# A change to a kernel

A Trainium2 kernel in Tile. Each change is traced through the code before it is run; then its result is given, and at the end why.

## The inputs

From the reference program:

~~~python
D_MODEL = 1024
BATCH = 1
SEQ = 1024
DEPTH = 1
PLE_DIM = 256
NORM_EPS = 1e-6
S5_WIDTH = 512
S5_GROUP = 16
S5_GROUPS = S5_WIDTH // S5_GROUP
S5_STATE = 64
S5_DT_MIN = 1e-3
S5_DT_MAX = 1e-1
LRU_WIDTH = 1280
LRU_HEADS = 10
LRU_HEAD_DIM = LRU_WIDTH // LRU_HEADS
LRU_C = 8.0
CONV_WIDTH = 4
IN_SPLITS = (
    S5_WIDTH,
    2 * S5_WIDTH,
    2 * S5_WIDTH + LRU_WIDTH,
    2 * S5_WIDTH + 2 * LRU_WIDTH,
    2 * S5_WIDTH + 2 * LRU_WIDTH + D_MODEL,
)
IN_COLS = 2 * S5_WIDTH + 2 * LRU_WIDTH + 2 * D_MODEL
kernel_name = 'hybrid_s5_rglru_gated_parallel'
~~~

The reference program's inputs, by name, type and shape:

~~~text
x: float32 [1, 1024, 1024]
p: float32 [1, 1, 1024, 256]
g_pre: float32 [1, 1024]
w_in: float32 [1, 1024, 5632]
s5_a_re: float32 [1, 32, 64]
s5_a_im: float32 [1, 32, 64]
s5_log_dt: float32 [1, 32]
s5_b_re: float32 [1, 32, 64, 16]
s5_b_im: float32 [1, 32, 64, 16]
s5_c_re: float32 [1, 32, 16, 64]
s5_c_im: float32 [1, 32, 16, 64]
s5_d: float32 [1, 512]
w_glu: float32 [1, 512, 1024]
w_bs: float32 [1, 512, 1024]
conv_w: float32 [1, 4, 1280]
conv_b: float32 [1, 1280]
lru_w_a: float32 [1, 10, 128, 128]
lru_b_a: float32 [1, 1280]
lru_w_x: float32 [1, 10, 128, 128]
lru_b_x: float32 [1, 1280]
lru_lambda: float32 [1, 1280]
w_bl: float32 [1, 1280, 1024]
w_out: float32 [1, 1024, 1024]
g_post: float32 [1, 1024]
w_ple: float32 [1, 256, 1024]
w_ple_gate: float32 [1, 1024, 1024]
~~~

## The kernel

This version passes the check below. Parts that the changes do not touch are left out, as marked.

~~~python
import math
from contextlib import ExitStack
import concourse.bass as bass
import concourse.tile as tile
from concourse import mybir
from concourse._compat import with_exitstack
from concourse.masks import make_identity
F32 = mybir.dt.float32
F32R = mybir.dt.float32r
I32 = mybir.dt.int32
AF = mybir.ActivationFunctionType
ALU = mybir.AluOpType
PSUM = bass.MemoryType.PSUM
DRAM = bass.MemoryType.DRAM
P = 128
NT = 1024
HT = 512
ND = 8
NS = 4
NL = 10
EPS = 1e-6
MAGIC = 12582912.0
# ... lines 23 to 25 left out
TWO_PI = (6.28125, 0.0019340515136718750, 1.2552365660667419e-06, -4.6957524e-10)
CPAR = (("g_pre", 8), ("g_post", 8), ("lam", 10), ("b_a", 10), ("b_x", 10), ("conv_b", 10), ("conv_w", 40))
SPAR = (("a_re", 16), ("a_im", 16), ("log_dt", 16), ("d_skip", 32),
        ("b_re", 256), ("b_im", 256), ("c_re", 256), ("c_im", 256))
PARTS = ("A11", "S2", "A12", "S3", "S1", "A22", "S4")
# ... lines 31 to 33 left out
    def chunk(names):
        first = len(blocks)
        blocks.extend(names)
        return (first, len(names))
    def cut(c):
        for o in range(0, c[1], 4):
            quads.append(("plain", c, o, min(4, c[1] - o)))
    def col(name, m, ks):
        return [(name, k, m) for k in ks]
    def plain(names):
        for o in range(0, len(names), 8):
            cut(chunk(names[o:o + 8]))
    def pairs(name, rows, nk, gates=None, parts=PARTS):
        h = nk // 2
        lo, hi = range(h), range(h, nk)
        c0 = chunk([b for ks in (lo, hi) for r in rows for b in col(name, r[0], ks)])
        c1 = chunk([b for ks in (lo, hi) for r in rows for b in col(name, r[1], ks)])
        for n, part in enumerate(parts):
            quads.append((part, c0, c1, 4))
            if n == 0 and gates is not None:
                plain([("w_a", gates, 0), ("w_x", gates, 0)])
# ... lines 55 to 80 left out
        for _ in range(2):
# ... lines 82 to 84 left out
BLOCKS, QUADS = weight_plan()
class Weights:
    RING = 6
    RAW = 4
    def __init__(self, ctx, tc, src):
        self.nc = tc.nc
        self.src = src
        self.rawp = ctx.enter_context(tc.tile_pool(name="wraw", bufs=self.RAW))
        self.tmp = ctx.enter_context(tc.tile_pool(name="wtmp", bufs=1))
        self.ring = ctx.enter_context(tc.tile_pool(name="wring", bufs=self.RING))
        self.raws = {}
        self.live = [[], []]
# ... lines 97 to 102 left out
    def load(self, c):
        if c[1] == 2:
            t = self.tmp.tile([P, 2 * P], F32, tag="rawg", name=f"wraw{self.loads}")
        else:
            t = self.rawp.tile([P, 8 * P], F32, tag="raw", name=f"wraw{self.loads}")
        self.loads += 1
        self.nc.sync.dma_start(t[:, :c[1] * P], self.src[:, c[0] * P:(c[0] + c[1]) * P])
        return t
    def fetch(self, upto):
        while self.fetched <= min(upto, len(QUADS) - 1):
            q = QUADS[self.fetched]
            need = 2 if q[0] == "A11" else 1 if q[0] == "plain" and q[2] == 0 else 0
            small = need == 1 and q[1][1] == 2
            live = self.live[small] = [i for i in self.live[small] if i >= len(self.done)]
            if need + len(live) > (1 if small else self.RAW):
                return
            if need:
                last = self.fetched + (6 if need == 2 else 1 if q[1][1] > 4 else 0)
                last += need == 2 and self.fetched + 1 < len(QUADS) and QUADS[self.fetched + 1][0] == "plain"
                live += [last] * need
                self.raws[self.fetched] = [self.load(c) for c in q[1:1 + need]]
            elif q[0] == "plain":
                self.raws[self.fetched] = self.raws[self.fetched - 1]
            self.fetched += 1
    def sum(self, upto):
        G = self.nc.gpsimd
        while len(self.ready) <= min(upto, len(QUADS) - 1):
            i = len(self.ready)
            self.fetch(i)
            q = QUADS[i]
            s = self.sums
            def add(name, a, b, op, into=None):
                if into is None:
                    s[name] = self.tmp.tile([P, HT], F32, tag=name, name=f"w{name}_{i}")
                else:
                    s[name] = s[into]
                G.tensor_tensor(s[name], s[a], s[b], op)
            if q[0] == "plain":
                _, c, o, n = q
                self.ready.append((self.raws[i][0][:, o * P:(o + n) * P], n))
                continue
            if q[0] == "A11":
                r0, r1 = self.raws[i]
                s.update(A11=r0[:, :HT], A12=r0[:, HT:], A21=r1[:, :HT], A22=r1[:, HT:])
            elif q[0] == "S2":
                add("S1", "A21", "A22", ALU.add)
                add("S2", "S1", "A11", ALU.subtract)
            elif q[0] == "S3":
                add("S3", "A11", "A21", ALU.subtract, "A21")
            elif q[0] == "S4":
                add("S4", "A12", "S2", ALU.subtract, "S2")
            self.ready.append((s[q[0]], 4))
    def make(self, upto):
        nc = self.nc
        while len(self.done) <= min(upto, len(QUADS) - 1):
            i = len(self.done)
            self.sum(i)
            src, n = self.ready[i]
            t = self.ring.tile([P, 2, 4, P], F32R, tag="q", name=f"wq{i}")
            hi = t[:, 0].rearrange("p b m -> p (b m)")[:, :n * P]
            lo = t[:, 1].rearrange("p b m -> p (b m)")[:, :n * P]
            nc.scalar.activation(hi, src, AF.Copy)
            nc.gpsimd.tensor_tensor(lo, src, hi.bitcast(F32), ALU.subtract)
            self.done.append(t)
    def next(self):
        self.make(self.pos)
        t = self.done[self.pos]
        n = QUADS[self.pos][3]
        self.pos += 1
        return [(t[:, 0, b, :], t[:, 1, b, :]) for b in range(n)]
    def ahead(self, held=1):
        n = self.pos + self.RING - 1 - held
        self.make(n)
        self.fetch(n + 8)
        self.sum(n + 2)
@with_exitstack
# ... lines 179 to 187 left out
):
    nc = tc.nc
    V, S, G, T = nc.vector, nc.scalar, nc.gpsimd, nc.tensor
    const = ctx.enter_context(tc.tile_pool(name="const", bufs=1))
    dram = ctx.enter_context(tc.tile_pool(name="dram", bufs=1, space=DRAM))
    pp = ctx.enter_context(tc.tile_pool(name="pp", bufs=6, space=PSUM))
    px = ctx.enter_context(tc.tile_pool(name="px", bufs=2, space=PSUM))
    W = Weights(ctx, tc, w)
    pages = ctx.enter_context(tc.tile_pool(name="pages", bufs=1))
    page_pool = {i: pages for i in range(14)}
    def page(i, name, dt=F32R):
        return page_pool[i].tile([P, 2 * NT], dt, tag=f"pg{i}", name=name)
    ple_d = dram.tile([ND, P, NT], F32, name="ple_d")
    sgl_d = dram.tile([ND, P, NT], F32, name="sgl_d")
    sgs_d = dram.tile([ND, P, NT], F32, name="sgs_d")
    sil_d = dram.tile([NS, P, NT], F32, name="sil_d")
    ms_d = dram.tile([ND, P, NT], F32, name="ms_d")
    yl_d = dram.tile([NL, P, NT], F32, name="yl_d")
    u_d = dram.tile([NS, 8, 16, 8, P], F32, name="u_d")
    y_d = dram.tile([NS, 8, 16, 8, P], F32, name="y_d")
    def cst(shape, name, value=None, dt=F32):
        t = const.tile(shape, dt, name=name)
        if value is not None:
            V.memset(t, value)
        return t
# ... lines 213 to 226 left out
    HALF = [slice(0, HT), slice(HT, NT)]
    def split(hi, lo, src, eng=None):
        S.activation(hi, src, AF.Copy)
        (eng or V).tensor_tensor(lo, src, hi.bitcast(F32), ALU.subtract)
    def three(ps, wb, xb, start, stop, more=False):
        (wh, wl), (xh, xl) = wb, xb
        T.matmul(ps, wh, xh, start=start, stop=False, skip_group_check=more)
        T.matmul(ps, wh, xl, start=False, stop=False, skip_group_check=more)
        T.matmul(ps, wl, xh, start=False, stop=stop, skip_group_check=more)
    def bank(name):
        return pp.tile([P, HT], F32, tag="pp", name=name)
    bg = []
    def tick():
        for g in list(bg):
            if next(g, bg) is bg:
                bg.remove(g)
    def drain():
        while bg:
            tick()
    def plain(nk, rhs, name, halves=(0, 1), wblocks=None):
        ps = {h: bank(f"ps_{name}_{h}") for h in halves}
        k = 0
        while k < nk:
            if wblocks is None:
                W.ahead()
            for wb in (wblocks or W.next()):
                for h in halves:
                    three(ps[h], wb, rhs(k, h), k == 0, k == nk - 1)
                k += 1
            if wblocks is None:
                tick()
        return ps
    def two(nk, rhs, name, pre=lambda k: None):
        ps = [[bank(f"ps_{name}{t}_{h}") for h in range(2)] for t in range(2)]
        for k0 in range(0, nk, 4):
            wb = W.next()
            if k0 + 4 <= nk:
                wb += W.next()
            n = len(wb) // 2
            for k in range(k0, k0 + n):
                pre(k)
                if k % 2 == 0:
                    W.ahead(2)
                for t in range(2):
                    for h in range(2):
                        three(ps[t][h], wb[t * n + k - k0], rhs(k, h), k == 0, k == nk - 1)
                tick()
        return ps
    def strassen(ops, kh, npr, pool, name, dest, done, early_12=False, post=lambda: None):
        rng = range(npr)
        def run(op, banks, start):
            W.ahead()
            q = W.next()
            for i in rng:
                for k in range(kh):
                    three(banks[i], q[i * kh + k], ops[op](k), start and k == 0, k == kh - 1, not start)
            tick()
        def banks(n):
            return [bank(f"{name}{n}{i}") for i in rng]
        xs = banks("X")
        run("B11", xs, True)
        u2 = pool if isinstance(pool, list) else [
            pool.tile([P, HT], F32, tag=f"u2{i}", name=f"{name}u2{i}", bufs=2 if npr == 1 else 1) for i in rng]
        for i in rng:
            S.activation(u2[i], xs[i], AF.Copy)
        post()
        ys = banks("Y")
        run("T2", ys, True)
        for i in rng:
            V.tensor_tensor(u2[i], u2[i], ys[i], ALU.add)
        post()
        run("B21", xs, False)
        for i in rng:
            done(i, "11", xs[i])
        post()
        mid = [("T3", banks("Z"), "21", "T4"), ("T1", banks("W"), "12", "B22")]
        if early_12:
            mid.reverse()
        c22 = [dest(i, "22") for i in rng]
        for n, (op, bs, _, _) in enumerate(mid):
            run(op, bs, True)
            for i in rng:
                V.tensor_tensor(c22[i], c22[i] if n else u2[i], bs[i], ALU.add)
                if n:
                    done(i, "22", c22[i])
            post()
        for n, (_, bs, which, op) in enumerate(mid):
            run(op, bs, False)
            for i in rng:
                c = dest(i, which)
                c = u2[i] if n and c is None else c
                V.tensor_tensor(c, u2[i], bs[i], ALU.add)
                done(i, which, c)
            post()
# ... lines 321 to 337 left out
    def tok_rstd(pool, ssq, n, name, res, diag=None):
        nch = n // P
        ps = px.tile([P, HT], F32, tag="px", name=f"pst_{name}")
        for c in range(nch):
            T.matmul(ps[:, c:c + 1], ssq[:, c * P:(c + 1) * P], ones[:, 0:1], start=True, stop=True)
        yield
        v = pool.tile([P, 4, ND], F32, tag="rs", name=f"rs_{name}")
        var, r, t, sd = (v[:, i, :nch] for i in range(4))
        V.tensor_scalar(var, ps[:, :nch], 1.0 / (ND * P), EPS, ALU.mult, ALU.add)
        S.activation(sd, var, AF.Sqrt)
        V.reciprocal(r, sd)
        V.tensor_tensor(t, r, r, ALU.mult)
        V.tensor_tensor(t, t, var, ALU.mult)
        V.tensor_scalar(t, t, -0.5, 1.5, ALU.mult, ALU.add)
        V.tensor_tensor(r, r, t, ALU.mult)
        if diag is None:
            diag = pool.tile([P, nch * P], F32, tag="diag", name=f"diag_{name}")
        diag = diag.rearrange("p (c t) -> p c t", c=nch)
        for h in range(n // HT):
            pb = px.tile([P, HT], F32, tag="px", name=f"psb_{name}_{h}")
            for c in range(4):
                cc = 4 * h + c
                (G if h else V).tensor_scalar(diag[:, cc, :], ident, r[:, cc:cc + 1], None, ALU.mult)
            yield
            for c in range(4):
                cc = 4 * h + c
                T.matmul(pb[:, c * P:(c + 1) * P], ones, diag[:, cc, :], start=True, stop=True)
            res.append(pb)
        yield
    def pexp(take, src, n):
# ... lines 368 to 374 left out
        V.tensor_scalar(si, kf, 126.0, 8388608.0, ALU.add, ALU.mult)
        sc = si.bitcast(F32)
        yield
        V.tensor_scalar(q, x0, 1.0 / math.factorial(9), None, ALU.mult)
        for d in range(8, 0, -1):
            V.scalar_tensor_tensor(q, q, 1.0 / math.factorial(d), x0, ALU.add, ALU.mult)
        yield
        V.scalar_tensor_tensor(e, q, 1.0, sc, ALU.add, ALU.mult)
        V.tensor_scalar(e, e, 2.0, None, ALU.mult)
        V.tensor_tensor(m1, q, sc, ALU.mult)
        V.tensor_scalar(q, sc, 0.5, None, ALU.subtract)
        V.tensor_tensor(m1, m1, q, ALU.add)
        V.tensor_scalar(m1, m1, 2.0, None, ALU.mult)
        return e, m1
    def quarter(t):
        return t.rearrange("p (k n) -> p k n", n=HT)
    tc.swap_default_side()
    s5x = ExitStack()
    sk = s5x.enter_context(tc.tile_pool(name="sk", bufs=1))
    pctx = ExitStack()
    pro = pctx.enter_context(tc.tile_pool(name="pro", bufs=1))
    xt = pro.tile([P, ND, NT], F32, name="xt")
    def two_rows(i, name, dt=F32):
        return page(i, name, dt).rearrange("p (k n) -> p k n", k=2)
    sdp = two_rows(9, "sdp")
    ssq = sdp[:, 0]
    pf, p_hi, p_lo = two_rows(12, "pf"), two_rows(3, "p_hi", F32R), two_rows(6, "p_lo", F32R)
    sqs = two_rows(7, "sqs")
    ple_sb = [two_rows(i, f"ple_sb{i}") for i in (4, 5, 13, 8)]
    scratch = page(2, "scratch", F32)
    NPAR = sum(n for _, n in SPAR)
    pt = scratch[:, :NPAR - 512]
    ET = mybir.EngineType
    ctx.enter_context(tc.manual_schedule(engines={ET.PE, ET.DVE, ET.Activation, ET.Pool}))
    cc = sk.tile([P, 3, 256], F32, name="cc")
    bb = sk.tile([P, 2, 256], F32, name="bb")
    dd = sk.tile([16, 32, 16], F32, name="dd")
    r8 = sk.tile([P, 16], F32, name="r8")
    sinp = sk.tile([P, 128], F32, name="sinp")
    cosp = sk.tile([P, 128], F32, name="cosp")
    pw = sk.tile([P, 2, 9, 16], F32, name="pw")
    toep = sk.tile([P, 4, P], F32, name="toep")
    tq64 = sk.tile([P, 84], F32, name="tq64")
    G.memset(toep, 0.0)
    def load_x(ks):
        for k in ks:
            nc.sync.dma_start(xt[:, k, :], x[k * P:(k + 1) * P, :])
    W.fetch(0)
    for k in range(2):
        for h in range(2):
            nc.sync.dma_start(pf[:, k, HALF[h]], p[k * P:(k + 1) * P, HALF[h]])
    nc.sync.dma_start(cp_t, cpar)
    nc.sync.dma_start(pt, spar[:, :NPAR - 512])
    W.fetch(1)
    load_x(range(0, 3))
    W.fetch(2)
    load_x(range(3, 6))
    W.fetch(3)
    load_x(range(6, 8))
    W.fetch(7)
    nc.sync.dma_start(cc[:, :2], spar[:, NPAR - 512:].rearrange("p (r n) -> p r n", r=2))
    W.make(0)
    for k in range(2):
        for h in range(2):
            split(p_hi[:, k, HALF[h]], p_lo[:, k, HALF[h]], pf[:, k, HALF[h]])
    W.make(1)
    def g16(t):
        return t.rearrange("p (i c) -> p i c", i=16)
    pw_r, pw_i = pw[:, 0], pw[:, 1]
    bb_r, bb_i = g16(bb[:, 0]), g16(bb[:, 1])
    def s5_params():
        used = [NPAR - 512]
        def take(n):
            used[0] += n
            assert used[0] <= 2 * NT
            return scratch[:, used[0] - n:used[0]]
        pv = {}
        o = 0
        for nm, n in SPAR[:-2]:
            pv[nm] = pt[:, o:o + n]
            o += n
        ex_in = take(26)
        V.tensor_copy(ex_in[:, 0:16], pv["log_dt"])
        V.scalar_tensor_tensor(ex_in[:, 16:26], cp["lam"], -1.0, cp["lam"], ALU.mult, ALU.min)
        ex1, _ = yield from pexp(take, ex_in, 26)
        dt = ex1[:, 0:16]
        el = ex1[:, 16:26]
        yield
        z, z2, lg = take(10), take(10), take(10)
        V.tensor_scalar(z, el, 2.0, None, ALU.add)
        V.reciprocal(z, z)
        V.tensor_tensor(z, z, el, ALU.mult)
        V.tensor_tensor(z2, z, z, ALU.mult)
        V.tensor_scalar(lg, z2, 1.0 / 19.0, None, ALU.mult)
# ... lines 469 to 479 left out
        V.tensor_scalar(mg_in[:, 16:32], mg_in[:, 0:16], 8.0, None, ALU.mult)
        ex2, em2 = yield from pexp(take, mg_in, 32)
        mag, em1 = ex2[:, 0:16], em2[:, 0:16]
        V.tensor_copy(r8, ex2[:, 16:32])
# ... lines 484 to 495 left out
        S.activation(sn, ph, AF.Sin, scale=0.5)
        S.activation(cs, ph, AF.Sin, scale=-0.5, bias=halfpi)
# ... lines 498 to 533 left out
        V.tensor_tensor(zr, zr, tz, ALU.add)
        V.tensor_tensor(zr, zr, den, ALU.mult)
        yield
        V.tensor_tensor(zi, ni, lr, ALU.mult)
        V.tensor_tensor(tz, nr, li, ALU.mult)
        V.tensor_tensor(zi, zi, tz, ALU.subtract)
        V.tensor_tensor(zi, zi, den, ALU.mult)
        bt = g16(take(256))
        zrb = zr.unsqueeze(2).to_broadcast([P, 16, 16])
        zib = zi.unsqueeze(2).to_broadcast([P, 16, 16])
        yield
        V.tensor_tensor(bb_r, g16(pv["b_re"]), zrb, ALU.mult)
        V.tensor_tensor(bt, g16(pv["b_im"]), zib, ALU.mult)
        V.tensor_tensor(bb_r, bb_r, bt, ALU.subtract)
        yield
        V.tensor_tensor(bb_i, g16(pv["b_im"]), zrb, ALU.mult)
        V.tensor_tensor(bt, g16(pv["b_re"]), zib, ALU.mult)
        V.tensor_tensor(bb_i, bb_i, bt, ALU.add)
        yield
        V.tensor_scalar(cc[:, 2], cc[:, 1], -1.0, None, ALU.mult)
        V.tensor_tensor(
            dd, ident[:16, :16].unsqueeze(1).to_broadcast([16, 32, 16]),
            pv["d_skip"][:16].unsqueeze(2).to_broadcast([16, 32, 16]), ALU.mult)
    prep = s5_params()
    def prep_steps(n):
        for _ in range(n):
            next(prep, None)
    prep_steps(3)
    def square(k):
        S.activation(sqs[:, k % 2] if k else ssq, xt[:, k, :], AF.Square)
        if k == ND - 1:
            for h in range(2):
                V.tensor_tensor(ssq[:, HALF[h]], ssq[:, HALF[h]], sqs[:, k % 2, HALF[h]], ALU.add)
        elif k:
            V.tensor_tensor(ssq, ssq, sqs[:, k % 2], ALU.add)
        if 0 < k < ND - 1:
            prep_steps(1)
    def ple(m, wb):
        ps = plain(2, lambda k, h: (p_hi[:, k, HALF[h]], p_lo[:, k, HALF[h]]), f"ple{m}", wblocks=wb)
        sb = ple_sb[m // 2][:, m % 2]
        for h in range(2):
            S.activation(sb[:, HALF[h]], ps[h], AF.Copy)
        nc.sync.dma_start(ple_d[m], sb)
    rb = []
    stats = tok_rstd(pro, ssq, NT, "pre", rb, sdp[:, 1])
    after = {0: (0,), 1: (1, 2), 2: (3,), 3: (4, 5), 4: (6,), 5: (7,)}
    for m in range(ND):
        if m % 2 == 0:
            wb = W.next()
        if m == ND - 1:
            next(stats)
        ple(m, wb[2 * (m % 2):2 * (m % 2) + 2])
        for k in after.get(m, ()):
            square(k)
        if m in (1, 4):
            W.make(2 + m // 4)
        if m == ND - 2:
            W.make(5)
    for _ in stats:
        pass
    hq = {n: [quarter(page(i0 + j, f"h{n}{j}")) for j in range(2)]
          for n, i0 in (("B11", 0), ("B21", 4), ("B12", 10), ("B22", 12))}
    def hplain(k, h):
        hi, lo = hq[f"B{1 + k // 4}{1 + h}"]
        return hi[:, k % 4, :], lo[:, k % 4, :]
    def h_hi(k):
        for h in range(2):
            xs = xt[:, k, HALF[h]]
            V.scalar_tensor_tensor(xs, xs, gpre[:, k:k + 1], rb[h], ALU.mult, ALU.mult)
            S.activation(hplain(k, h)[0], xs, AF.Copy)
    def h_build(k):
        if k == 0:
            h_hi(0)
        if k + 1 < ND:
            h_hi(k + 1)
        for h in range(2):
            hi, lo = hplain(k, h)
            (G if h else V).tensor_tensor(lo, xt[:, k, HALF[h]], hi.bitcast(F32), ALU.subtract)
    def u_pair(m, pre):
        ps = two(ND, hplain, f"u{m}", pre)
        for t in range(2):
            for h in range(2):
                up = pro.tile([P, 8, 64], F32, tag=f"up{h}", name=f"up{h}_{m + t}")
                S.activation(up.rearrange("p j k -> p k j"), ps[t][h].rearrange("p (k j) -> p k j", j=8), AF.Copy)
                nc.sync.dma_start(
                    u_d[m + t].rearrange("g c j k -> (g c) j k")[:, :, 64 * h:64 * h + 64], up)
    u_pair(0, h_build)
    def t_build():
        yield
        for n, i0 in (("T2", 2), ("T3", 6), ("T1", 8)):
            hops[n] = [quarter(page(i0 + j, f"h{n}{j}")) for j in range(2)]
        for k in range(4):
            E = G if k == 3 else V
            q11, q12, q21, q22 = (xt[:, 4 * (a // 2) + k, HALF[a % 2]] for a in range(4))
            E.tensor_tensor(q11, q12, q11, ALU.subtract)
            E.tensor_tensor(q12, q22, q12, ALU.subtract)
            E.tensor_tensor(q22, q22, q11, ALU.subtract)
        yield
        for n, a in (("T2", 3), ("T3", 1), ("T1", 0)):
            for k in range(4):
                split(hops[n][0][:, k, :], hops[n][1][:, k, :], xt[:, 4 * (a // 2) + k, HALF[a % 2]],
                      G if k % 2 else V)
                if k % 2:
                    yield
        hops["T4"] = [quarter(page(10 + j, f"hT4{j}")) for j in range(2)]
        for k in range(4):
            q = xt[:, 4 + k, HALF[0]]
            V.tensor_tensor(q, q, xt[:, 4 + k, HALF[1]], ALU.subtract)
            split(hops["T4"][0][:, k, :], hops["T4"][1][:, k, :], q, G if k % 2 else V)
    hops = {n: hq[n] for n in ("B11", "B21", "B22")}
    def t_after_prep():
        for _ in prep:
            next(prep, None)
            next(prep, None)
            yield
        yield from t_build()
    bg.append(t_after_prep())
    u_pair(2, lambda k: None)
    drain()
    hop = {n: (lambda k, t=t: (t[0][:, k, :], t[1][:, k, :])) for n, t in hops.items()}
    pctx.close()
    ev = s5x.enter_context(tc.tile_pool(name="ev", bufs=2))
    wk = s5x.enter_context(tc.tile_pool(name="wk", bufs=1))
    c_re, c_im, c_nim = (g16(cc[:, i]) for i in range(3))
    cosv = cosp.rearrange("p (m i) -> p m i", m=8)
    sinv = sinp.rearrange("p (m i) -> p m i", m=8)
    s5 = {}
    def s5_table(hb):
        i0 = 2 * hb
        tt = wk.tile([P, 2, 2, P], F32, tag="tt", name=f"tt{hb}", bufs=2)
        s5["tt", hb] = tt
        sa = wk.tile([P, 2, 2, 64], F32, tag="sa", name=f"sa{hb}")
        sb = wk.tile([P, 2, 2, 64], F32, tag="sb", name=f"sb{hb}")
        V.memset(tt[:, 0, :, 0:1], 1.0)
        V.memset(tt[:, 1, :, 0:1], 0.0)
        for m in range(7):
            n = 1 << m
            er = cosv[:, m + 1, i0:i0 + 2].unsqueeze(1).unsqueeze(3).to_broadcast([P, 2, 2, n])
            ei = sinv[:, m + 1, i0:i0 + 2].unsqueeze(1).unsqueeze(3).to_broadcast([P, 2, 2, n])
            src = tt[:, :, :, 0:n]
            V.tensor_tensor(sa[:, :, :, :n], src, er, ALU.mult)
            V.tensor_tensor(sb[:, :, :, :n], src, ei, ALU.mult)
            V.tensor_tensor(tt[:, 0, :, n:2 * n], sa[:, 0, :, :n], sb[:, 1, :, :n], ALU.subtract)
            V.tensor_tensor(tt[:, 1, :, n:2 * n], sa[:, 1, :, :n], sb[:, 0, :, :n], ALU.add)
            if m >= 3:
                yield
    def powers(t, hb, sl):
        return t[:, sl, 2 * hb:2 * hb + 2].rearrange("p d i -> p i d").unsqueeze(3)
    def s5_out_weights(hb):
        i0 = 2 * hb
        ca_r, ca_i = (wk.tile([P, 2, 9, 16], F32, tag=f"ca_{n}", name=f"ca_{n}{hb}", bufs=2) for n in "ri")
        s5["ca", hb] = (ca_r, ca_i)
        t9 = wk.tile([P, 4, P], F32, tag="kt", name=f"t9_{hb}").rearrange("p g m -> p (g m)")[:, :288]
        t9 = t9.rearrange("p (i d c) -> p i d c", i=2, d=9)
        pr, pi = (powers(t, hb, slice(0, 9)).to_broadcast([P, 2, 9, 16]) for t in (pw_r, pw_i))
        cr, ci, cn = (t[:, i0:i0 + 2, :].unsqueeze(2).to_broadcast([P, 2, 9, 16]) for t in (c_re, c_im, c_nim))
        G.tensor_tensor(ca_r, pr, cr, ALU.mult)
# ... lines 691 to 695 left out
    def s5_main(hb, table):
        b, i0, g0 = hb // 2, 2 * hb, 4 * (hb % 2)
        ta = wk.tile([P, 2, 2, P], F32, tag="ta", name=f"ta{hb}")
        tb = wk.tile([P, 2, 2, P], F32, tag="tb", name=f"tb{hb}")
        U = wk.tile([P, 4, P], F32, tag="U", name=f"U{hb}")
        for j in range(8):
            nc.sync.dma_start(U[16 * j:16 * j + 16], u_d[b][g0:g0 + 4, :, j, :].rearrange("g c k -> c g k"))
        tt = s5["tt", hb]
        ca_r, ca_i = s5["ca", hb]
        wt = ta.rearrange("p r i (j c) -> p r i j c", j=8)
        wu = tb[:, 0].rearrange("p i (j c) -> p i j c", j=8)
        qr, qi = (powers(t, hb, slice(7, None, -1)).to_broadcast([P, 2, 8, 16]) for t in (pw_r, pw_i))
        br, bi = (t[:, i0:i0 + 2, :].unsqueeze(2).to_broadcast([P, 2, 8, 16]) for t in (bb_r, bb_i))
        V.tensor_tensor(wt[:, 0], qr, br, ALU.mult)
# ... lines 710 to 714 left out
        dec = wk.tile([P, 2, 2, P], F32, tag="dec", name=f"dec{hb}")
# ... lines 716 to 718 left out
        ps = px.tile([P, HT], F32, tag="px", name=f"pwin{hb}")
# ... lines 720 to 723 left out
        win = wk.tile([P, 2, 2, P], F32, tag="win", name=f"win{hb}")
        S.activation(win.rearrange("p r i n -> p (r i n)"), ps, AF.Copy)
        yield
        kt = wk.tile([P, 4, P], F32, tag="kt", name=f"kt{hb}")[:16]
        for g2 in range(2):
            ps = px.tile([P, HT], F32, tag="px", name=f"pkt{hb}_{g2}")
            rows = slice(64 * g2, 64 * g2 + 64)
            for i in range(2):
                for n, (bt_, ct_) in enumerate(((bb_r, ca_r), (bb_i, ca_i))):
                    T.matmul(ps[:16, i * P:(i + 1) * P], bt_[rows, i0 + i, :],
                             ct_[rows, i, 0:8, :].rearrange("p d c -> p (d c)"), start=n == 0, stop=n == 1)
            S.activation(kt[:, g2::2, :], ps[:16, :2 * P].rearrange("p (g m) -> p g m", g=2), AF.Copy)
        V.tensor_tensor(kt[:, :, 0:16], kt[:, :, 0:16], dd[:, 4 * hb:4 * hb + 4, :], ALU.add)
        for j in range(8):
            nc.sync.dma_start(toep[16 * j:16 * j + 16, :, 16 * j:P], kt[:, :, 0:P - 16 * j])
        yield
        pin = px.tile([P, 2, 2, P], F32, tag="px", name=f"pin{hb}")
        for i in range(2):
            for g2 in range(2):
                cols = slice(64 * g2, 64 * g2 + 64)
                for r in range(2):
                    T.matmul(pin[cols, r, i, :], win[:, r, i, cols], U[:, 2 * i + g2, :],
                             start=True, stop=True)
        next(table, None)
        yield
        q = wk.tile([P, 2, 2, P], F32, tag="q", name=f"q{hb}")
# ... lines 750 to 759 left out
        V.tensor_tensor_scan(qf, dec.rearrange("p r i k -> p (r i k)"), qf, 0.0, ALU.mult, ALU.add)
        next(table, None)
        e = P - 1
        V.tensor_tensor(ta, q, cosb, ALU.mult)
# ... lines 764 to 767 left out
        yield
        next(table, None)
        ysb = wk.tile([P, 4, P], F32, tag="kt", name=f"ysb{hb}")
        for g2 in range(2):
            ps = px.tile([P, HT], F32, tag="px", name=f"py{hb}_{g2}")
            rows = slice(64 * g2, 64 * g2 + 64)
            for i in range(2):
                gl = 2 * i + g2
                o_ = ps[:, i * P:(i + 1) * P]
                T.matmul(o_, toep[:, gl, :], U[:, gl, :], start=True, stop=False)
                for r, ct_ in enumerate((ca_r, ca_i)):
                    T.matmul(o_, ct_[rows, i, 1:9, :].rearrange("p d c -> p (d c)"), q[rows, r, i, :],
                             start=False, stop=r == 1)
            S.activation(ysb[:, g2::2, :], ps[:, :2 * P].rearrange("p (g k) -> p g k", g=2), AF.Gelu_apprx_tanh)
        for j in range(8):
            nc.sync.dma_start(y_d[b][g0:g0 + 4, :, j, :].rearrange("g c k -> c g k"), ysb[16 * j:16 * j + 16])
        for _ in table:
            pass
    def s5_all():
        yield from s5_table(0)
        s5_out_weights(0)
        yield
        for hb in range(8):
            table = s5_table(hb + 1) if hb < 7 else iter(())
            yield from s5_main(hb, table)
    def ev_tile(name):
        return ev.tile([P, HT], F32, tag="c", name=name, bufs=4)
    def light(wm, m, dst, silu, pool, tmp):
        def dest(i, which):
            return tmp(f"c{which}_{wm}")
        def done(i, which, c):
            row, h = m + int(which[0]) - 1, int(which[1]) - 1
            t = c
            if which == "11" or silu:
                t = tmp(f"sg{which}_{wm}")
            S.activation(t, c, AF.Sigmoid)
            if silu:
                V.tensor_tensor(t, t, c, ALU.mult)
            nc.sync.dma_start(dst[row][:, HALF[h]], t)
        strassen(hop, 4, 1, pool, f"L{wm}", dest, done)
    bg.append(s5_all())
    for m in range(0, ND, 2):
        light(36 + m, m, sgl_d, False, ev, ev_tile)
    for m in range(0, ND, 2):
        light(28 + m, m, sgs_d, False, ev, ev_tile)
    light(4, 0, sil_d, True, ev, ev_tile)
    drain()
    s5x.close()
    lctx = ExitStack()
    l1 = lctx.enter_context(tc.tile_pool(name="l1", bufs=1))
    def lru_pair(m):
        xp = l1.tile([P, NT + 3], F32, tag="xp", name=f"xp{m}")
        c = l1.tile([P, NT], F32, tag="c", name=f"c{m}", bufs=2)
        g = l1.tile([P, NT], F32, tag="g", name=f"g{m}", bufs=2)
        V.memset(xp[:, 0:3], 0.0)
        w_ = [conv_w[:, 4 * m + j:4 * m + j + 1] for j in range(4)]
        def taps(h, js):
            cs = c[:, HALF[h]]
            for j in js:
                xs = xp[:, h * HT + j:h * HT + j + HT]
                if j == 3:
                    V.tensor_scalar(cs, xs, w_[3], conv_b[:, m:m + 1], ALU.mult, ALU.add)
                else:
                    V.scalar_tensor_tensor(cs, xs, w_[j], cs, ALU.mult, ALU.add)
        def dest(i, which):
            if which == "12":
                return xp[:, 3 + HT:]
            return g[:, HALF[int(which[1]) - 1]]
        def done(i, which, v):
            if which == "11":
                S.activation(xp[:, 3:3 + HT], v, AF.Copy)
                bg.append(lru_rest(m, taps, c, g))
            elif which == "12":
                taps(1, (3, 0, 1, 2))
        strassen(hop, 4, 1, l1, f"R{m}", dest, done, True)
    def lru_rest(m, taps, c, g):
# ... lines 844 to 847 left out
        chl = [l1.tile([P, 2, HT], F32R, tag=f"chl{h}", name=f"chl{m}{h}") for h in range(2)]
        split(chl[0][:, 0], chl[0][:, 1], c[:, HALF[0]])
        yield
        yield
        r = l1.tile([P, NT], F32, tag="r", name=f"r{m}")
        i = l1.tile([P, NT], F32, tag="i", name=f"i{m}")
        wb = W.next()
        def gates(h):
            for t, b, bias in ((r, wb[0], b_a), (i, wb[1], b_x)):
                ps = px.tile([P, HT], F32, tag="px", name=f"pg{m}{h}")
                three(ps, b, (chl[h][:, 0], chl[h][:, 1]), True, True)
                S.activation(t[:, HALF[h]], ps, AF.Sigmoid, bias=bias[:, m:m + 1])
        gates(0)
        split(chl[1][:, 0], chl[1][:, 1], c[:, HALF[1]])
        yield
        ta = l1.tile([P, NT], F32, tag="ta", name=f"lta{m}")
        sq = l1.tile([P, NT], F32, tag="sq", name=f"sq{m}")
        gates(1)
        S.activation(sq, g, AF.Sigmoid)
        yield
        S.activation(ta, r, AF.Tanh, scale=sp8[:, m:m + 1])
        V.tensor_tensor(i, i, c, ALU.mult)
        V.tensor_tensor(g, g, sq, ALU.mult)
        yield
        S.activation(r, r, AF.Exp, scale=nsp8[:, m:m + 1])
        yield
        S.activation(sq, r, AF.Square)
        yield
        V.scalar_tensor_tensor(ta, sq, 1.0, ta, ALU.add, ALU.mult)
        S.activation(ta, ta, AF.Sqrt)
        V.tensor_tensor(i, i, ta, ALU.mult)
        V.tensor_tensor_scan(sq, r, i, 0.0, ALU.mult, ALU.add)
        for _ in range(3 if m < NL - 1 else 1):
            yield
        V.tensor_tensor(g, sq, g, ALU.mult)
        nc.sync.dma_start(yl_d[m], g)
    for m in range(NL):
        lru_pair(m)
    def op_pages(names, idx):
        t = {n: page(i, f"{names}{n}").rearrange("p (s k n) -> p s k n", s=2, k=2)
             for n, i in zip(("B11", "T2", "B21", "T3", "T1", "T4", "B22"), idx)}
        return t, {n: (lambda k, v=v: (v[:, 0, k, :], v[:, 1, k, :])) for n, v in t.items()}
    gops = {}
    gel = []
    def gel_load():
        for i in range(2):
            gel.append(page(i, f"gel{i}", F32).rearrange("p (k j c) -> p k j c", k=2, j=8))
        for b in range(NS):
            nc.sync.dma_start(gel[b // 2][:, b % 2], y_d[b].rearrange("g c j k -> (g c) j k"))
    yl = [None] * NL
    def yl_page(m):
        t = page(2 + m, f"yl{m}", F32).rearrange("p (s n) -> p s n", s=2)
        nc.sync.dma_start(t[:, 1], yl_d[m])
        yl[m] = t.bitcast(F32R)
        return t
    def yl_split(m, t):
        if m in (6, 8):
            S.activation(yl[m][:, 0], t[:, 1], AF.Copy)
        else:
            V.tensor_copy(yl[m][:, 0], t[:, 1])
        (G if m in (2,) else V).tensor_tensor(yl[m][:, 1], t[:, 1], t[:, 0], ALU.subtract)
    def yl_make():
        ts = []
        for pages_, splits in ((0, 0), (2, 0), (4, 0), (6, 1), (8, 2), (9, 3), (10, 4), (10, 7), (10, 8), (10, 10)):
            while len(ts) < pages_:
                ts.append(yl_page(len(ts)))
            if splits == 4:
                gel_load()
            while yl_done[0] < splits:
                yl_split(yl_done[0], ts[yl_done[0]])
                yl_done[0] += 1
            yield
    yl_done = [0]
    ylg = yl_make()
    bg.append(ylg)
    spare = []
    for tag, nb in (("xp", 1), ("c", 2)):
        t = l1.tile([P, NT + 3 if tag == "xp" else NT], F32, tag=tag, name=f"spare_{tag}", bufs=nb)
        spare += [t[:, HALF[0]], t[:, HALF[1]]]
    def spare_tile(name):
        spare.append(spare.pop(0))
        return spare[-1]
    light(6, 2, sil_d, True, l1, spare_tile)
    for gen in [g for g in bg if g is not ylg]:
        for _ in gen:
            pass
        bg.remove(gen)
    lctx.close()
    rp = ctx.enter_context(tc.tile_pool(name="rp", bufs=1))
    page_pool.update({i: rp for i in (14, 15, 16, 17, 18)})
    hctx = ExitStack()
    h2 = hctx.enter_context(tc.tile_pool(name="h2", bufs=1))
    def gel_build():
        while ylg in bg:
            yield
        gt, gop = op_pages("ge", range(12, 19))
        gops.update(gop)
        gq = [gel[a // 2][:, :, :, 64 * (a % 2):64 * (a % 2) + 64].rearrange("p k j c -> p k c j")
              for a in range(4)]
        yield from build_ops(
            gq, {n: [v[:, s].rearrange("p k (c j) -> p k c j", j=8) for s in range(2)] for n, v in gt.items()},
            lambda: V)
    def ylr(k, h):
        return yl[k][:, 0, HALF[h]], yl[k][:, 1, HALF[h]]
    def bl(ds):
        gs = {}
        for d in ds:
            for h in range(2):
                gs[d, h] = h2.tile([P, HT], F32, tag=f"g{d % 2}{h}", name=f"blg{d}{h}")
                nc.sync.dma_start(gs[d, h], sgl_d[d][:, HALF[h]])
        ps = two(NL, ylr, "bl") if len(ds) > 1 else [plain(NL, ylr, f"bl{ds[0]}")]
        for t, d in enumerate(ds):
            for h in range(2):
                V.tensor_tensor(gs[d, h], gs[d, h], ps[t][h], ALU.mult)
                nc.sync.dma_start(ms_d[d][:, HALF[h]], gs[d, h])
    bg.append(gel_build())
    bl((0, 1))
    bl((2,))
    drain()
    ysf = [page(i, f"ysf{i}", F32).rearrange("p (k n) -> p k n", k=2) for i in range(2)]
    for js, kk in (((0, 2), 0), ((1, 3), 1)):
        for i in range(2):
            nc.sync.dma_start(ysf[i][:, kk, :], sil_d[js[i]])
    et = quarter(page(11, "et", F32))
    ec = [h2.tile([P, HT], F32, tag=f"g0{i}", name=f"ec{i}") for i in range(2)]
    def glu(kk):
        def dest(i, which):
            return {"12": None, "22": ec[i], "21": et[:, 2 + i, :]}[which]
        def done(i, which, v):
            y = ysf[i][:, kk, HALF[int(which[1]) - 1]]
            if which[0] == "1":
                t = et[:, 2 + i, :]
                S.activation(t, v, AF.Sigmoid)
                V.tensor_tensor(y, y, t, ALU.mult)
            if which == "21":
                V.tensor_tensor(y, y, v, ALU.mult)
            elif which == "12":
                V.tensor_tensor(y, y, ec[i], ALU.mult)
        strassen(gops, 2, 2, [et[:, i, :] for i in range(2)], f"E{kk}", dest, done)
# ... lines 987 to 989 left out
    def ys_build():
        t = yl_page(NL - 1)
        yield
        yl_split(NL - 1, t)
        for kk in range(2):
            yield from build_ops([ysf[a // 2][:, kk, HALF[a % 2]] for a in range(4)],
                                 {n: [v[:, s, kk, :] for s in range(2)] for n, v in yt.items()}, lambda: V)
    bg.append(ys_build())
    for d in range(3, ND):
        bl((d,))
    drain()
    mpg = ((3, 4, 5, 6), (7, 8, 9, 10))
    def quads8(idx, name):
        t = [[quarter(page(idx[2 * s + q], f"{name}{s}{q}")) for q in range(2)] for s in range(2)]
        return lambda s, k: t[s][k // 4][:, k % 4, :]
    mt = [quads8(mpg[h], f"mg{h}") for h in range(2)]
    gsp = [quarter(page(i, f"gsp{i}", F32)) for i in (0, 11)]
    mlp = quarter(page(1, "mlp", F32))
    ftp = quarter(page(2, "ftp", F32))
    slot = [0, 0]
    todo, late, mls = [], [], []
    def prefetch():
        while len(mls) < min(len(todo), 3):
            _, _, row, h = todo[len(mls)]
            slot[1] += 1
            ml = mlp[:, slot[1] % 4, :]
            nc.sync.dma_start(ml, ms_d[row][:, HALF[h]])
            mls.append(ml)
    def merge(n):
        for _ in range(min(n, len(todo))):
            g, v, row, h = todo.pop(0)
            ml = mls.pop(0)
            prefetch()
            if v is not None:
                V.tensor_tensor(g, g, v, ALU.mult)
            (G if row % 4 == 1 else V).tensor_tensor(g, g, ml, ALU.add)
            S.activation(mt[h](0, row), g, AF.Copy)
            late.append((mt[h](1, row), g, mt[h](0, row).bitcast(F32)))
            if len(late) > 1:
                V.tensor_tensor(*late.pop(0), ALU.subtract)
    for d in range(0, ND, 4):
        def dest(i, which, d=d):
            return None if which == "12" else ftp[:, 2 * int(which[1]) - 2 + i, :]
        def done(i, which, v, d=d):
            row, h = d + 2 * i + int(which[0]) - 1, int(which[1]) - 1
            n = slot[0] = slot[0] + 1
            g = gsp[n // 4 % 2][:, n % 4, :]
            nc.sync.dma_start(g, sgs_d[row][:, HALF[h]])
            if which == "11":
                V.tensor_tensor(g, g, v, ALU.mult)
                v = None
            todo.append((g, v, row, h))
            prefetch()
        u2 = [h2.tile([P, HT], F32, tag=f"g{d // 4}{i}", name=f"Fu{i}{d}") for i in range(2)]
        strassen(yop, 2, 2, u2, f"F{d}", dest, done, post=lambda: merge(1 + len(todo) // 4))
    def merge_rest():
        while todo:
            merge(2)
            yield
        while late:
            V.tensor_tensor(*late.pop(0), ALU.subtract)
        load_x()
    bg.append(merge_rest())
    x1p = []
    def load_x():
        for i in (11, 12, 13, 14):
            x1p.append(page(i, f"x1{i}", F32).rearrange("p (k n) -> p k n", k=2))
        for k in range(ND):
            nc.sync.dma_start(x1p[k // 2][:, k % 2], x[k * P:(k + 1) * P, :])
    def x1(k, h):
        return x1p[k // 2][:, k % 2, HALF[h]]
    plp, sbp, sqp = (quarter(page(i, n, F32)) for i, n in ((0, "plp"), (1, "sbp"), (2, "sqp")))
    def out_half(h):
        mix = [quarter(page(15 + 2 * h + q, f"mix{h}{q}", F32)) for q in range(2)]
        ssq = sqp[:, h, :]
# ... lines 1065 to 1085 left out
    x1hl = {}
    def post_half(h, mix, ssq):
        out_ = []
        yield from tok_rstd(po, ssq, HT, f"post{h}", out_)
        rb = out_[0]
        x1hl[h] = hl = quads8(mpg[h], f"x1hl{h}")
        for k in range(ND):
            mk = mix[k // 4][:, k % 4, :]
            V.tensor_tensor(mk, mk, rb, ALU.mult)
            V.scalar_tensor_tensor(x1(k, h), mk, gpost[:, k:k + 1], x1(k, h), ALU.mult, ALU.add)
            split(hl(0, k), hl(1, k), x1(k, h))
            yield
    def gate_half(h, hl):
        for m in range(ND):
            pl = plp[:, m % 4, :]
            nc.sync.dma_start(pl, ple_d[m][:, HALF[h]])
            ps = plain(ND, lambda k, _: (hl(0, k), hl(1, k)), f"pg{h}{m}", (h,))[h]
            sb = sbp[:, m % 4, :]
            S.activation(sb, ps, AF.Sigmoid)
            V.tensor_tensor(sb, sb, pl, ALU.mult)
            V.tensor_tensor(sb, sb, x1(m, h), ALU.add)
            nc.sync.dma_start(out[m * P:(m + 1) * P, HALF[h]], sb)
# ... lines 1108 to 1110 left out
    po = ctx.enter_context(tc.tile_pool(name="po", bufs=1))
# ... lines 1112 to 1118 left out
def kernel(**inputs):
# ... lines 1120 to 1123 left out
    def cols(v):
        return v.reshape(-1, P).T
# ... lines 1126 to 1131 left out
    def states(v):
        return v.reshape(16, P).T
    def chans(v):
        return v.reshape(16, P, 16).transpose(1, 0, 2).reshape(P, 256)
    v = {
# ... lines 1137 to 1146 left out
        "d_skip": np.tile(a["s5_d"][0].reshape(32, 16).T, (8, 1)),
# ... lines 1148 to 1161 left out
    aps = [
        nc.dram_tensor(n, t.shape, mybir.dt.from_np(t.dtype), kind="ExternalInput").ap()
        for n, t in arrays.items()
    ]
    aps.append(nc.dram_tensor("out_t", (NT, NT), F32, kind="ExternalOutput").ap())
# ... lines 1167 to 1171 left out
~~~

## The check

Each version is built for the chip and then run in the instruction-level simulator with its race detector on. The run must end, and the outputs must be finite and agree with the reference within bounds. A version can fail by a data race, a semaphore race, a deadlock, NaN or inf, wrong values, a read of memory that it has not written, or a refusal by the build. The simulator fills memory that was never written with NaN and refuses most reads of bytes that still belong to an earlier tile. Tile gives a tile its slot at its first write; tiles of one tag take their slots in the order in which the code first writes them, while other ready work may be reordered; a deadlock over slots is found when the kernel is built. The race detector takes semaphore waits and drains, with what follows from them, as order. Queue order serves between TensorE's matmuls and transposes, except in the row-tile case below; on another engine it does not order a compute instruction's write after an earlier compute instruction's read, whatever the distance. It also counts as data races, when nothing orders them, two engines on one PSUM bank and 32-partition quadrant, reads included; two matmuls from different row tiles of one tiling mode into one bank and quadrant; and two Pool instructions in which different Q7 cores both read or both write the same 16 partitions, the cores being counted from each operand's start partition. A wait on an engine's compute instruction covers its earlier compute instructions. Most reads of SBUF or PSUM bytes last written under another tensor's name are refused, padding included.

## Change 1, to the kernel above

~~~diff
--- before.py
+++ after.py
@@ -399,7 +399,7 @@
     sdp = two_rows(9, "sdp")
     ssq = sdp[:, 0]
     pf, p_hi, p_lo = two_rows(12, "pf"), two_rows(3, "p_hi", F32R), two_rows(6, "p_lo", F32R)
-    sqs = two_rows(7, "sqs")
+    sqs = [two_rows(i, f"sqs{i}") for i in (0, 1)]
     ple_sb = [two_rows(i, f"ple_sb{i}") for i in (4, 5, 13, 8)]
     scratch = page(2, "scratch", F32)
     NPAR = sum(n for _, n in SPAR)
@@ -431,13 +431,13 @@
     load_x(range(3, 6))
     W.fetch(3)
     load_x(range(6, 8))
-    W.fetch(7)
     nc.sync.dma_start(cc[:, :2], spar[:, NPAR - 512:].rearrange("p (r n) -> p r n", r=2))
     W.make(0)
     for k in range(2):
         for h in range(2):
             split(p_hi[:, k, HALF[h]], p_lo[:, k, HALF[h]], pf[:, k, HALF[h]])
     W.make(1)
+    W.fetch(7)
     def g16(t):
         return t.rearrange("p (i c) -> p i c", i=16)
     pw_r, pw_i = pw[:, 0], pw[:, 1]
@@ -558,16 +558,14 @@
     def prep_steps(n):
         for _ in range(n):
             next(prep, None)
-    prep_steps(3)
+    prep_steps(5)
     def square(k):
-        S.activation(sqs[:, k % 2] if k else ssq, xt[:, k, :], AF.Square)
-        if k == ND - 1:
-            for h in range(2):
-                V.tensor_tensor(ssq[:, HALF[h]], ssq[:, HALF[h]], sqs[:, k % 2, HALF[h]], ALU.add)
-        elif k:
-            V.tensor_tensor(ssq, ssq, sqs[:, k % 2], ALU.add)
-        if 0 < k < ND - 1:
-            prep_steps(1)
+        sq = sqs[k % 2][:, k // 2 % 2] if k else ssq
+        S.activation(sq, xt[:, k, :], AF.Square)
+        if k:
+            for h in range(2) if k == ND - 1 else (slice(None),):
+                s = HALF[h] if k == ND - 1 else h
+                V.tensor_tensor(ssq[:, s], ssq[:, s], sq[:, s], ALU.add)
     def ple(m, wb):
         ps = plain(2, lambda k, h: (p_hi[:, k, HALF[h]], p_lo[:, k, HALF[h]]), f"ple{m}", wblocks=wb)
         sb = ple_sb[m // 2][:, m % 2]
@@ -576,7 +574,7 @@
         nc.sync.dma_start(ple_d[m], sb)
     rb = []
     stats = tok_rstd(pro, ssq, NT, "pre", rb, sdp[:, 1])
-    after = {0: (0,), 1: (1, 2), 2: (3,), 3: (4, 5), 4: (6,), 5: (7,)}
+    after = {0: (0,), 1: (1, 2), 2: (3,), 3: (4,), 4: (5, 6), 5: (7,)}
     for m in range(ND):
         if m % 2 == 0:
             wb = W.next()
@@ -585,9 +583,9 @@
         ple(m, wb[2 * (m % 2):2 * (m % 2) + 2])
         for k in after.get(m, ()):
             square(k)
-        if m in (1, 4):
-            W.make(2 + m // 4)
-        if m == ND - 2:
+        if m in (1, 3):
+            W.make(2 + m // 3)
+        if m == ND - 1:
             W.make(5)
     for _ in stats:
         pass
@@ -606,23 +604,29 @@
             h_hi(0)
         if k + 1 < ND:
             h_hi(k + 1)
+        prep_steps(1)
         for h in range(2):
             hi, lo = hplain(k, h)
             (G if h else V).tensor_tensor(lo, xt[:, k, HALF[h]], hi.bitcast(F32), ALU.subtract)
     def u_pair(m, pre):
         ps = two(ND, hplain, f"u{m}", pre)
+        ups = quarter(page(9 - m // 2, f"up{m}", F32))
         for t in range(2):
             for h in range(2):
-                up = pro.tile([P, 8, 64], F32, tag=f"up{h}", name=f"up{h}_{m + t}")
+                up = ups[:, 2 * t + h].rearrange("p (j k) -> p j k", j=8)
                 S.activation(up.rearrange("p j k -> p k j"), ps[t][h].rearrange("p (k j) -> p k j", j=8), AF.Copy)
                 nc.sync.dma_start(
                     u_d[m + t].rearrange("g c j k -> (g c) j k")[:, :, 64 * h:64 * h + 64], up)
     u_pair(0, h_build)
     def t_build():
-        yield
+        for _ in range(3):
+            prep_steps(3)
+            yield
+        for _ in prep:
+            pass
         for n, i0 in (("T2", 2), ("T3", 6), ("T1", 8)):
             hops[n] = [quarter(page(i0 + j, f"h{n}{j}")) for j in range(2)]
-        for k in range(4):
+        for k in (3, 0, 1, 2):
             E = G if k == 3 else V
             q11, q12, q21, q22 = (xt[:, 4 * (a // 2) + k, HALF[a % 2]] for a in range(4))
             E.tensor_tensor(q11, q12, q11, ALU.subtract)
@@ -633,21 +637,14 @@
             for k in range(4):
                 split(hops[n][0][:, k, :], hops[n][1][:, k, :], xt[:, 4 * (a // 2) + k, HALF[a % 2]],
                       G if k % 2 else V)
-                if k % 2:
-                    yield
+            yield
         hops["T4"] = [quarter(page(10 + j, f"hT4{j}")) for j in range(2)]
         for k in range(4):
             q = xt[:, 4 + k, HALF[0]]
             V.tensor_tensor(q, q, xt[:, 4 + k, HALF[1]], ALU.subtract)
             split(hops["T4"][0][:, k, :], hops["T4"][1][:, k, :], q, G if k % 2 else V)
     hops = {n: hq[n] for n in ("B11", "B21", "B22")}
-    def t_after_prep():
-        for _ in prep:
-            next(prep, None)
-            next(prep, None)
-            yield
-        yield from t_build()
-    bg.append(t_after_prep())
+    bg.append(t_build())
     u_pair(2, lambda k: None)
     drain()
     hop = {n: (lambda k, t=t: (t[0][:, k, :], t[1][:, k, :])) for n, t in hops.items()}
~~~

### Trace

1. The diff, hunk by hunk.
   - `sqs` leaves page tag pg7 and becomes two tiles on pg0 and pg1 (`sqs0`, `sqs1`).
   - `W.fetch(7)` moves from before the `cc` load to after `W.make(1)`.
   - `prep_steps(3)` becomes 5. `square` picks `sqs[k % 2][:, k // 2 % 2]` and no longer steps `prep`.
   - `after` moves square 5 from m=3 to m=4. The `W.make` calls move to m = 1, 3 and 7.
   - `h_build` gains `prep_steps(1)`.
   - `u_pair` drops the `pro` tags up0/up1 and takes `page(9 - m // 2, f"up{m}", F32)`.
   - `t_build` absorbs the rest of `prep`, runs the k loop as (3, 0, 1, 2), and yields once per operand. `t_after_prep` goes.

2. `sqs`: which tiles share pg0 and pg1? The next user is `hq["B11"]` with i0=0, pages 0 and 1. It is first written in `h_hi`, after every `square` has been emitted. The last read of `sqs` is the DVE add of k=7: `sqs[1][:, 1]`, since 7 // 2 % 2 = 1. Trips:
   - k=1 uses `sqs[1][:,0]`.
   - k=2 uses `sqs[0][:,1]`.
   - k=3 uses `sqs[1][:,1]`.
   - k=4 uses `sqs[0][:,0]`.
   - k=5 uses `sqs[1][:,0]` again, after the k=1 add; Tile places that wait.

   Each slice is `[P, 1024]`, written by ACT before DVE reads it. For k=7 the slices are HALF[0] and HALF[1]; otherwise `slice(None)` covers the row. The values are the same sums as before, in the same k order.

3. `W.fetch(7)` moved. `make(0)` and `make(1)` call `sum(i)`, which calls `fetch(i)`; quads 0 to 3 were already reached by `W.fetch(0)` to `W.fetch(3)`. `fetch` returns when the raw buffers are full, so the later call only admits at least as many loads, because `len(self.done)` is larger. No raw tile is written earlier than its slot count allows.

4. The make order. `W.next` runs at m=0, 2, 4, 6, for quads 0 to 3. `W.make(2)` comes at m=1 and `W.make(3)` at m=3 (2 + 3 // 3 = 3), each before its use. `W.make(5)` at m=7 brings six quads, wq0 to wq5, into a ring of six. That fits without waiting for a slot.

5. `prep` stepped later. It reads `scratch` (pg2) and writes `bb`, `cc`, `dd` and the tables, part of it in left-out lines. Does it end before pg2 goes to T2? In `t_build`, `for _ in prep: pass` stands before the `hops` pages are taken and written, so all its accesses precede T2's first write. `cc[:, :2]` comes from a DMA issued before `prep` is created. This is closed as far as the printed lines go.

6. `up0` on pg9. The earlier tile is `sdp` (ssq and the diag row). `for _ in stats: pass` emits all its readers before `u_pair(0)`. The results go on in PSUM as `rb`, not in `sdp`. So `up0` takes pg9 once those readers are done. Its view `ups[:, 2 * t + h]` is `[P, 512]`, rearranged to `[P, 8, 64]`, the old shape. Its four DMAs to `u_d` are all issued before the next tenant `hT11` is first written. This page changes hands in order.

7. `up2` on pg8: 9 - 2 // 2 = 8. Who else holds tag pg8? First `ple_sb8`, whose last use is the DMA `nc.sync.dma_start(ple_d[m], sb)` at m=7. Then comes T1 in `(("T2", 2), ("T3", 6), ("T1", 8))`: `hT10` on pg8 and `hT11` on pg9. Which is written first, `hT10` or `up2`?

8. Counting ticks in `u_pair(2)`. `two(8, ...)` runs k0 = 0 and 4. For quads of four blocks, `wb` holds 8 and n = 4. `tick()` stands inside the k loop, so there are 8 ticks, k=0 to 7, before `two` returns. The single generator in `bg` is `t_build()`:
   - ticks 1, 2, 3: `prep_steps(3)` and a yield each;
   - tick 4: the rest of `prep`, the `hops` tiles, the q11/q12/q22 subtractions, yield;
   - tick 5: four splits into T2 (pg2, pg3), yield;
   - tick 6: four splits into T3 (pg6, pg7), yield;
   - tick 7: four splits into T1. `S.activation(hi, src, AF.Copy)` makes the first write of `hT10`, on pg8;
   - tick 8: T4 on pg10 and pg11, and the generator ends.

   After that, `two` returns and `ups = quarter(page(9 - m // 2, ...))` is taken. The first write of `up2` is therefore behind the first write of `hT10`.

9. Could the slot of pg8 be shared or freed in between? `pages` has `bufs=1`, and all tiles of one tag share that one slot in the order of first writes. `hT10` is the hi half of T1, in `hop["T1"]`, read by `run(op, bs, True)` in every `strassen(hop, ...)`: the nine `light` calls, the ten `lru_pair` calls and `light(6, ...)`. All of these come after `u_pair(2)` in the code. So `up2` may be written only after the last of those matmuls.

10. Can those matmuls run without `up2`? The writer of `up2` is `S.activation(up.rearrange(...), ps[t][h]...)`. PE, DVE, ACT and Pool are under `manual_schedule`, which keeps ACT in code order. Every later ACT instruction stands behind that blocked write, among them `S.activation(u2[i], xs[i], AF.Copy)` of the first `strassen`.

    Independently, the four `ps_u2` banks stay held, for the blocked copies are their readers. `pp` has 6 banks, so X and Y take the last two, and the next bank (Z, from the third kind of product) has none. The DVE add into `u2` also waits for the ACT copy. T1's matmuls cannot be reached, so `hT10` is never released.

11. Was this wait present before the change? No: `up` lived in `pro` under tags up0 and up1, with no link to pg8. The `drain()` after `u_pair(2)` does not help, since the generator has already finished. Even if tick counts shifted by one, T1 would need to fall after tick 8 to avoid the order; it falls on tick 7.

12. The remaining places. Processing k=3 first merely emits Pool's subtractions earlier, on separate slices of `xt`. One yield per operand changes interleaving, and with it the tick on which T1 is split. The x2 splits read `xt` slices after their subtractions, under Tile's dependencies.

13. Weighing. The pages 0, 1 and 9 hand over in order. Page 8 does not: `up2` waits for `hT10`, whose readers wait behind `up2`'s writer on ACT. The cycle depends on no timing, and the slot deadlock is found while the kernel is built, before any value could be wrong. The forecast is a deadlock.

Verdict before the run: it deadlocks (chance of passing: 4 in 100).

### Result

The version deadlocked.

~~~text
DeadlockException: Deadlock detected!
Tile wraw33_3313 (needed by I-3314, InstDMACopy from kernel.py::109) is waiting for a slot of tag 'rawg' of pool 'wtmp' (bufs=1); all of that tag's slots are held by wraw30_3142.
Tile wraw12_945 (needed by I-946, InstDMACopy from kernel.py::109) is waiting for a slot of tag 'raw' of pool 'wraw' (bufs=4); all of that tag's slots are held by wraw10_570, wraw11_572, wraw8_455, wraw9_457.
Tile up2_865 (needed by I-866, InstActivation from kernel.py::617) is waiting for a slot of tag 'pg8' of pool 'pages' (bufs=1); all of that tag's slots are held by hT10_759.
Tile U1_1296 (needed by I-1297, InstDMACopy from kernel.py::699) is waiting for a slot of tag 'U' of pool 'wk' (bufs=1); all of that tag's slots are held by U0_1040.
If the tiles on a line above must be live at the same time, raise bufs= for their tag or give some of them another tag.
  line 1164, in kernel: with tile.TileContext(nc) as tc:
~~~

## Trying a fix

Steps 7 to 10 found it: up2_865 (I-866) waits for pg8, held by hT10_759; wraw33, wraw12 and U1 are later loads stalled behind it. The second staging buffer needs storage that no operand takes over; after tick 8 `xt` has no reader left.

~~~diff
--- before.py
+++ after.py
@@ -611,5 +611,5 @@
     def u_pair(m, pre):
         ps = two(ND, hplain, f"u{m}", pre)
-        ups = quarter(page(9 - m // 2, f"up{m}", F32))
+        ups = xt[:, :4, :HT] if m else quarter(page(9, f"up{m}", F32))
         for t in range(2):
             for h in range(2):
~~~

`up2` now lies in four `[P, 512]` slices of live `xt`, so it asks for no slot. T1 and T4 are split by tick 8, before those writes, and Tile makes the writes wait for these reads. `up0` keeps pg9, first written before `hT11`. The pool grows by nothing, and `ev` and `wk` wait for the four DMAs. The remaining risk is a second fault hidden in the moved weight or `prep` steps. Chance of passing: 88 in 100.

The patched version passed the check.

The pass confirms that page pg8 was the fault and that `xt` can hold the second product's output; no run tested a hunk alone, and the patched version was not run on a chip. "later loads stalled behind it" is likely: the message shows no such link. The patch cures the fault. It gives up the page for the second product, whose copies now wait for T1's reads of `xt`. "Tile makes the writes wait for these reads" holds for T1 but not for T4: the copies write `xt[:, :4, :HT]`, and T4 reads `xt[:, 4 + k, ...]`, so no overlap orders them. The former `pro` tags were another place.

## Why change 1 failed

The rule comes from the stated check: a tile takes its slot at its first write, and tiles of one tag follow the order of those writes in the code. On a one-slot tag, a waiting tile is safe only if the holder's last read depends on nothing that waits for that tile. Before the change the output had its own tags in `pro`, so no operand of the later products stood ahead of it.

On a chip. The build stops while the instructions are being ordered, so no program exists and nothing reaches a chip.

The trace in hindsight. Steps 8 and 9 decided it, and their counts hold: T1 is split on tick 7, ahead of the output's first write.

Step 10 is false in "Independently": the four `ps_u2` banks do stay held, but the bank shortage is not independent of ACT order. Y is released by a DVE add once the ACT copy into `u2` has run, and Z could then take its slot. Nor is Z where PE would stop: in code order `run("B21", xs, False)` comes first and writes X again, so it must wait for the ACT copy that reads X. The message lists no wait on `pp`.

That ACT order was read from the name `manual_schedule`; no printed line defines it. Step 5 rested partly on left-out lines of `s5_params`; the message lists no wait on pg2, and the patched version passes with that hunk in place. The pass shows no second fault behind the first.

To carry over. When a change moves a tile onto a one-slot tag, list that tag's other tiles in order of first write, counting the ticks of background generators. Check that the tile ahead can have its last read without anything that waits on the new tile.
